# A change to a kernel

A Trainium2 kernel in raw Bass. Each change is traced through the code before it is run; then its result is given, and at the end why.

## The inputs

From the reference program:

~~~python
D_MODEL = 1024
BATCH = 1
SEQ = 512
DEPTH = 2
DEC_BATCH = 8
DEC_SEQ = 4
PAST_LEN = 1024
PAGE_SIZE = 128
D_MIX = D_MODEL
A_WIDTH = D_MIX // 2
A_HD = 64
A_HEADS = A_WIDTH // A_HD
A_KV = 2
A_G = A_HEADS // A_KV
CMP_BLOCK = 64
TOPK = 16
WINDOW = 512
Q_BLOCK = 64
ROPE_THETA = 10000.0
FORCE = float(A_G + 1)
M_WIDTH = D_MIX - A_WIDTH
M_HEADS = 4
M_DV = M_WIDTH // M_HEADS
M_DK = M_DV // 2
M_CHUNK = 64
D_FF = ((8 * D_MODEL) // 3 + 127) // 128 * 128
CONV_W = 3
EPS = 1e-6
IN_SPLITS = (A_HEADS * A_HD, 2 * A_KV * A_HD, 2 * A_KV * A_HD, 2 * A_KV * A_HD, 3 * A_HEADS,
             M_HEADS * M_DK, M_HEADS * M_DK, M_WIDTH, M_WIDTH, 2 * M_HEADS)
IN_WIDTH = sum(IN_SPLITS)
kernel_name = 'nsa_mlstm_convffn_hybrid_step'
F32 = jnp.float32
~~~

The reference program's inputs, by name, type and shape:

~~~text
x_prompt: float32 [1, 512, 1024]
x_sample: float32 [8, 4, 1024]
cache_cmp_kv: float32 [2, 80, 128, 2, 2, 64]
cache_sel_kv: float32 [2, 80, 128, 2, 2, 64]
cache_win_kv: float32 [2, 8, 512, 2, 2, 64]
state_mlstm_C: float32 [2, 8, 4, 64, 128]
state_mlstm_n: float32 [2, 8, 4, 64]
state_mlstm_m: float32 [2, 8, 4]
state_ffn_conv: float32 [2, 8, 2, 2816]
page_table: int32 [8, 8]
c_prompt: float32 [1, 1024]
c_sample: float32 [8, 1024]
norm1_g: float32 [2, 1024]
norm2_g: float32 [2, 1024]
w_mod: float32 [2, 1024, 6144]
b_mod: float32 [2, 6144]
w_in: float32 [2, 1024, 2848]
b_if: float32 [2, 8]
mlstm_norm_g: float32 [2, 512]
w_out: float32 [2, 1024, 1024]
w_up: float32 [2, 1024, 5632]
w_conv: float32 [2, 3, 2816]
b_conv: float32 [2, 2816]
w_down: float32 [2, 2816, 1024]
final_g: float32 [1024]
~~~

## The kernel

This version passes the check below. Parts that the changes do not touch are left out, as marked.

~~~python
import numpy as np
import concourse.bass as bass
from concourse import mybir
from contextlib import ExitStack
D = 1024
SEQ = 512
DEPTH = 2
NB = 8
NT = 4
PAST = 1024
PAGE = 128
N_PHYS = 80
HD = 64
AH = 8
KV = 2
AG = AH // KV
BLK = 64
WINDOW = 512
MH = 4
DK = 64
DV = 128
FF = 2816
EPS = 1e-6
KC = D // 128
TS = NB * NT
TT = SEQ + TS
HALF = TT // 2
PT_ = SEQ // 128
NPG = PAST // PAGE
NEG = -1e30
C_Q, C_KC, C_KS, C_KW, C_G = 0, 512, 768, 1024, 1280
C_MQ, C_MK, C_MV, C_MO, C_IF = 1304, 1560, 1816, 2328, 2840
IN_W = 2848
IN_SLABS = [(512 * i, min(512, IN_W - 512 * i)) for i in range(6)]
FC = FF // 128
U = 16
UPW = 2 + SEQ + NB * (NT + 2)
_NAMES = ["ident", "ones", "causal", "causalT", "cos", "sin", "cmpadd", "cmp01", "ind8", "ind64", "hmask",
          "ind2", "slide", "sum32", "samegroup", "iota", "newadd", "winadd", "tokrow", "hsel", "rowtok",
          "onehot", "samebatch", "inbatch", "inbatchT", "lastT"]
_SEQ_NAMES = ["seg", "pen"]
def shape_constants():
# ... lines 43 to 61 left out
    c["ind64"] = np.tile(ind8[:, :, None, :], (1, 1, 8, 1)).astype(f)
# ... lines 63 to 71 left out
    c["iota"] = np.tile(np.arange(1, 16, dtype=f), (128, 1))
    tb, tt = np.arange(TS) // NT, np.arange(TS) % NT
# ... lines 74 to 90 left out
    c["seg"] = np.tile(seg, (128, 1))
    c["pen"] = np.tile(np.where(seg == 0, NEG, 0).astype(f), (128, 1))
# ... lines 93 to 95 left out
    c["inbatch"] = np.tile((np.arange(NB)[:, None] == tb[None, :]).astype(f)[None], (128, 1, 1))
# ... lines 97 to 103 left out
_WIDTHS = [a.shape[1] for a in shape_constants()][:len(_NAMES)]
def trunk_program(nc, A, O):
    F = mybir.dt.float32
    FR = mybir.dt.float32r
    I32 = mybir.dt.int32
    ACT = mybir.ActivationFunctionType
    ALU = mybir.AluOpType
    X = mybir.AxisListType.X
# ... lines 112 to 114 left out
    with ctx:
        def sb(name, shape, dt=F):
            return ctx.enter_context(nc.sbuf_tensor(name, shape, dt))
        rounded = {}
        def sb_both(name, shape):
            t = sb(name, shape)
            n = 4 * int(np.prod(shape[1:]))
            rounded[name] = nc.alloc_sbuf_tensor_at(name + "_r", shape, FR, offset=nc.sbuf_base - n)
            return t
        def fr(a):
            return bass.AP(tensor=rounded[a.tensor.name], offset=a.offset, ap=a.ap)
        cst = sb("shape_constants", [128, sum(_WIDTHS)])
        at, K = 0, {}
# ... lines 128 to 131 left out
        def view(name, pattern, **kw):
            return K[name].rearrange(pattern, **kw)
        cos, sin = view("cos", "p (t d) -> p t d", t=5), view("sin", "p (t d) -> p t d", t=5)
        xT = sb("xT", [128, KC, TT])
        xnT = sb_both("xnT", [128, KC, TT])
        NSLAB = 3
        slab = [sb_both(f"slab{i}", [128, 4096]) for i in range(NSLAB)]
        big = sb_both("big", [128, 12288])
# ... lines 140 to 142 left out
        work = sb_both("work", [128, 10496])
# ... lines 144 to 153 left out
        RT = sb("RT", [128, 5, 4, MH])
# ... lines 155 to 157 left out
        ps = [ctx.enter_context(nc.psum_tensor(f"ps{i}", [128, 512], F)) for i in range(8)]
        class carve:
            def __init__(self, region):
                self.r, self.at = region, 0
            def __call__(self, *shape):
                n = int(np.prod(shape))
                a = self.r[:, self.at:self.at + n]
                self.at += n
                assert self.at <= self.r.shape[1], (self.at, self.r.shape)
                if len(shape) == 1:
                    return a
                names = "abcd"[:len(shape)]
                return a.rearrange(f"p ({' '.join(names)}) -> p {' '.join(names)}",
                                   **{names[i]: shape[i] for i in range(1, len(shape))})
# ... lines 172 to 181 left out
        E, W = w(1280), w(1280)
# ... lines 183 to 191 left out
        TH = w(12, SEQ)
        qs, Pb, PTb = w(2, SEQ), w(2, SEQ), w(2, SEQ)
# ... lines 194 to 197 left out
        nmax, den = w(U), w(U)
        rg = w(2)
        w = carve(work)
        KT = w(2, 1024)
# ... lines 202 to 210 left out
        spg = [paged((slab[1], slab[2], slab[0], big)[b // 2][:, 2048 * (b % 2):2048 * (b % 2) + 2048]) for b in range(NB)]
        wpg = [paged(big[:, 4096 + 1024 * b:4096 + 1024 * b + 1024]) for b in range(NB)]
        w = carve(big)
        Cst, nst, Cnew = w(NB * MH, DV), w(NB * MH), w(NB * MH, DV)
        nnew, decayb = w(NB * MH), w(NB * MH)
        w = carve(work)
        Qm, kwb, Es, Ws = w(NB, TS), w(NB, DK), w(TS), w(TS)
        hs, hs2, h_small = w(512), w(512), w(32)
# ... lines 219 to 233 left out
        w.at = 2 * TT
        up = w(2, UPW)
        cwt, cbias, tail_g = w(6), w(2), w(TS)
        hiX = w(KC, TT)
        ulrow = w(FF)
        csrow = ulrow
        passed = ctx.enter_context(nc.semaphore("register_waits_passed"))
        def stand_alone(eng):
            eng.sem_inc(passed, 1)
        class Signal:
            def __init__(self, name, per_iter, trips=1, credit=0):
                self.sem = ctx.enter_context(nc.semaphore(name))
                self.name, self.per_iter, self.trips, self.credit = name, per_iter, trips, credit
            def at(self, k, L=0, j=0):
                k = k + self.credit
                assert not isinstance(k, int) or k >= 1, self.name
                return L * (self.per_iter * self.trips) + j * self.per_iter + k
        sig = Signal
        N_FENCE = 15
        stage_done = ctx.enter_context(nc.semaphore("stage_done"))
        def stage_end(n, L):
            return L * (4 * N_FENCE) + 4 * n
        PRO_LOADS = 16 * 6
        pro_silu, pro_ct = ctx.enter_context(nc.semaphore("c_silu")), ctx.enter_context(nc.semaphore("c_transposed"))
        pro_xt = ctx.enter_context(nc.semaphore("x_transposed"))
        pro_copy_p, pro_copy_s = ctx.enter_context(nc.semaphore("x_copied_prompt")), ctx.enter_context(nc.semaphore("x_copied_decode"))
        load_in = ctx.enter_context(nc.semaphore("prologue_loaded"))
# ... lines 261 to 263 left out
        stored = ctx.enter_context(nc.semaphore("outputs_stored"))
        STAGES = [("mod", (4, 4, 4)), ("in", (2, 2, 2)), ("pages", (1, 1, 1)), ("out", (1, 1, 0)), ("ffn", (5, 6, 6))]
        PARTS = {"mod": 1, "in": 1, "pages": 0, "out": 1, "ffn": 2}
# ... lines 267 to 273 left out
        slab_in = [ctx.enter_context(nc.semaphore(f"slab{s}_loaded")) for s in range(NSLAB)]
        slab_out = [ctx.enter_context(nc.semaphore(f"slab{s}_used")) for s in range(NSLAB)]
        def slab_loads(stage, i, L, j=0):
            s, m = i % NSLAB, PARTS[stage]
            return L * (16 * dmas[s]) + j * (16 * m) + 16 * (first_dma[stage, s] + m * (i // NSLAB + 1))
        mod_acc, mod_copy = sig("mod_accumulated", 3, 4), sig("mod_part_copied", 3, 4)
        rows_in = ctx.enter_context(nc.semaphore("layer_rows_loaded"))
        ROWS_PER_LAYER = 16 * 10
        rows_tr = sig("rows_transposed", 1)
        NRM = {}
        for nm in ("n1", "n2"):
            NRM[nm] = dict(sq=sig(nm + "_squared", KC), used=sig(nm + "_square_summed", KC),
                           var=sig(nm + "_var", 1), root=sig(nm + "_sqrt", 1), xr=sig(nm + "_scaled", KC))
        N_IN = 6 * 5
        IN_ORDER = [n for i in range(6) for n in ([5 * i, 5 * i - 1] if i else [0]) + [5 * i + t for t in (1, 2, 3)]] + [N_IN - 1]
        dp_acc, dp_copy = sig("decode_parts_accumulated", 6), sig("decode_parts_copied", 6)
        in_acc = sig("in_accumulated", N_IN)
# ... lines 291 to 314 left out
        cpg_in = [ctx.enter_context(nc.semaphore(f"cmp_pages{s}_loaded")) for s in range(2)]
        spg_in = [ctx.enter_context(nc.semaphore(f"sel_pages{g}_loaded")) for g in range(NB // 2)]
        wpg_in = [ctx.enter_context(nc.semaphore(f"win_rows{j}_loaded")) for j in range(2)]
# ... lines 318 to 327 left out
        st_in = ctx.enter_context(nc.semaphore("decode_state_loaded"))
# ... lines 329 to 334 left out
        cv_in, cv_t = ctx.enter_context(nc.semaphore("conv_history_loaded")), sig("history_transposed", 1)
        NG = 5
        u_acc, g_acc, u_cp = sig("u_accumulated", FC), sig("gate_accumulated", FC), sig("u_copied", FC)
        u_cv, u_si, u_h = sig("conv_done", FC, credit=2), sig("silu_done", FC), sig("hidden_done", FC, credit=1)
        w_hi, w_lo, h_hi, h_lo = sig("up_w_high", FC), sig("up_w_low", FC), sig("hidden_high", FC), sig("hidden_low", FC)
        x_hi, x_lo = sig("x_high", KC), sig("x_low", KC)
        d_hi, d_lo = sig("down_w_high", 2 * (NG + 1)), sig("down_w_low", 2 * (NG + 1))
        y_acc, y_add = sig("down_accumulated", 8 * (NG + 1)), sig("down_added", 8 * (NG + 1), credit=2)
        ul_t, ul_c = sig("tail_transposed", FC), sig("tail_copied", FC)
        block = ctx.enter_context(nc.Block())
        @block.sync
        def _(sp):
# ... lines 347 to 354 left out
            with sp.Fori(0, DEPTH) as L:
                def pages(dst, src, b, sem):
                    for p in range(NPG):
                        pg = sp.value_load(pages_sb[0:1, NPG * b + p:NPG * b + p + 1], min_val=0, max_val=N_PHYS - 1)
                        sp.dma_start(dst[:, p, :], src[bass.ds(pg + L * N_PHYS, 1)].squeeze(0)).then_inc(sem, 16)
                def load(stage, i, copies, j=0):
                    s = i % NSLAB
                    sp.wait_ge(slab_out[s], L * uses[s] + j + (first_use[stage, s] + i // NSLAB) + 1)
                    for dst, src in copies:
                        sp.dma_start(dst, src).then_inc(slab_in[s], 16)
                def sl(i, n, wd):
                    return slab[i % NSLAB][:, 0:n * wd].rearrange("p (k n) -> p k n", k=n)
# ... lines 367 to 392 left out
                def up_copies(c, q):
                    dst = slab[(1, 0)[c]][:, :]
                    dst = dst.rearrange("p (k h n) -> p k h n", k=8, h=2)
                    return [(dst[:, :, h, :], wup[L, :, :, h, q]) for h in range(2)]
                def down_copies(row, n):
                    dst = slab[2][:, 0:2 * n * D].rearrange("p (k n) -> p k n", n=D)
                    return [(dst[:, n * i:n * i + n, :], wdn[L, :, row(n * i), :]) for i in range(2)]
# ... lines 400 to 406 left out
        def _(pe):
            mm, tr = nc.tensor.matmul, nc.tensor.transpose
            def idn(n):
                return ident[0:n, 0:n]
# ... lines 411 to 424 left out
            def norm_sums(S, L=0, frees=None):
                for k in range(KC):
                    pe.wait_ge(S["sq"].sem, S["sq"].at(k + 1, L))
                    for b in range(2):
                        ins = mm(ps[b][:, 0:HALF], ones, sq[:, k % 2, HALF * b:HALF * b + HALF],
                                 start=k == 0, stop=k == KC - 1)
                        if frees is not None and k == 0 and b == 0:
                            ins.then_inc(slab_out[frees], 1)
                    ins.then_inc(S["used"].sem, 1)
            with pe.Fori(0, DEPTH) as L:
# ... lines 435 to 443 left out
                    def part(i):
                        pe.wait_ge(slab_in[i % NSLAB], slab_loads("mod", i, L, j))
                        wv = slab[i][:, :].rearrange("p (k n) -> p k n", k=8)
                        for r in range(2):
                            for q in range(4):
                                k = 4 * r + q
                                ins = mm(ps[i][32 * q:32 * q + 32, :], cT[:, k, :], wv[:, k, :], start=r == 0,
                                         stop=r == 1, tile_position=(0, 32 * q), skip_group_check=True)
                                if k == 0 and i == 1:
                                    ins.then_inc(slab_out[0], 1)
                        ins.then_inc(mod_acc.sem, 1)
                    def gather(i):
                        pe.wait_ge(mod_copy.sem, mod_copy.at(i + 1, L, j))
                        for c in range(4):
                            ins = mm(ps[7][:, bass.ds(j * 108 + 36 * i + 9 * c, 9)], modp[:, i, 128 * c:128 * c + 128],
                                     sel9, start=True, stop=True)
                        if i < 2:
                            ins.then_inc(slab_out[i + 1], 1)
# ... lines 462 to 474 left out
                def bank_free(n):
                    if n >= 8:
                        m = n - 8
                        copied = in_act if m % 2 == 0 else in_dve
                        pe.wait_ge(copied.sem, copied.at(m // 2 + 1, L))
                def sum_parts(i):
                    n, cw = 5 * i + 4, IN_SLABS[i][1]
                    pe.wait_ge(dp_copy.sem, dp_copy.at(i + 1, L))
                    mm(ps[n % 8][0:TS, 0:cw], K["sum32"], dpart[:, i % 2, 0:cw], start=True, stop=True).then_inc(in_acc.sem, 1)
# ... lines 484 to 508 left out
                def block_means(b):
                    pe.wait_ge(cpg_in[b % 2], L * (4 * 16 * NPG) + 16 * NPG * (b // 2 + 1))
                    for p in range(NPG):
                        mm(ps[6][:, 16 * b + 2 * p:16 * b + 2 * p + 2], cpg[b % 2][:, p, 0:128], K["ind2"], start=True, stop=True)
                    for p in range(NPG):
                        r = 16 * (b % 4) + 2 * p
                        ins = mm(ps[7][0:64, 256 + 128 * (b // 4):384 + 128 * (b // 4)], K["slide"][:, 62 - r:126 - r],
                                 cpg[b % 2][:, p, 128:256], start=b % 4 == 0 and p == 0, stop=b % 4 == 3 and p == NPG - 1)
                    ins.then_inc(d_cm.sem, 1)
# ... lines 518 to 547 left out
                for t in range(5):
                    M = 128 if t < 4 else TS
# ... lines 550 to 634 left out
                with pe.Fori(0, 4) as j:
                    units = [(hh, br, t) for hh in range(2) for br in range(2) for t in range(PT_)]
                    def scores(u):
                        hh, br, t = units[u]
                        mm(ps[u % 3][:, 0:128 * t + 128], qs[0:64, hh, 128 * t:128 * t + 128],
                                   TH[0:64, 8 + 2 * br + hh, 0:128 * t + 128], start=True, stop=True).then_inc(a_s.sem, 1)
                    def turn(u):
                        t = units[u][2]
                        pe.wait_ge(a_exp.sem, a_exp.at(u + 1, L, j))
                        for i in range(t + 1):
                            ins = tr(ps[3 + u % 2][:, 128 * i:128 * i + 128], Pb[:, u % 2, 128 * i:128 * i + 128], ident)
                        ins.then_inc(a_t.sem, 1)
                    def values(u):
                        hh, br, t = units[u]
                        pe.wait_ge(a_tc.sem, a_tc.at(u + 1, L, j))
                        if u >= 2:
                            pe.wait_ge(a_acc.sem, a_acc.at(u - 1, L, j))
                        c = (C_KS, C_KW)[br] + 128 + HD * hh
                        for i in range(t + 1):
                            ins = mm(ps[5 + u % 2][:, 0:HD], PTb[:, u % 2, 128 * i:128 * i + 128], proj[:, i, c:c + HD],
                                     start=i == 0, stop=i == t)
                        ins.then_inc(a_pv.sem, 1)
                    pe.wait_ge(q_stage.sem, q_stage.at(1, L, j))
                    pe.wait_ge(g_stage.sem, g_stage.at(1, L, j))
                    scores(0)
                    scores(1)
                    for u in range(U):
                        turn(u)
                        if u + 2 < U:
                            scores(u + 2)
                        if u >= 1:
                            values(u - 1)
                    values(U - 1)
# ... lines 668 to 805 left out
                for c in range(8):
                    i = c // 4
                    if c % 4 == 0:
                        pe.wait_ge(slab_in[i % NSLAB], slab_loads("out", i, L))
                    if c >= 4:
                        pe.wait_ge(o_add.sem, o_add.at(c - 3, L))
                    wv = slab[i][:, :].rearrange("p (k n) -> p k n", k=8)
                    for k in range(KC):
                        for b in range(2):
                            ins = mm(ps[2 * (c % 4) + b][:, 0:HALF], wv[:, k, 128 * (c % 4):128 * (c % 4) + 128],
                                     xnT[:, k, HALF * b:HALF * b + HALF], start=k == 0, stop=k == KC - 1)
                            if c == 4 and k == 0 and b == 0:
                                ins.then_inc(slab_out[0], 1)
                    ins.then_inc(o_acc.sem, 1)
                pe.drain().then_inc(stage_done, 1)
                pe.wait_ge(stage_done, stage_end(13, L))
# ... lines 822 to 831 left out
                def up(q, half, first=False, frees=None):
                    lo = slab[1 - q // 2][:, :].rearrange("p (k h n) -> p k h n", k=8, h=2)
                    cc = 128 * (q % 2)
                    for k in range(KC):
                        if first:
                            pe.wait_ge(x_lo.sem, x_lo.at(k + 1, L))
                        wh, wl = fr(hiU[:, q % 2, k, half, :]), fr(lo[:, k, half, cc:cc + 128])
                        for n, (wt, x) in enumerate(((wh, hiX), (wh, xnT), (wl, hiX))):
                            for b in range(2):
                                ins = mm(ps[2 * half + b][:, 0:HALF], wt, fr(x[:, k, HALF * b:HALF * b + HALF]),
                                         start=k == 0 and n == 0, stop=k == KC - 1 and n == 2)
                                if frees is not None and k == 0 and n == 0 and b == 0:
                                    ins.then_inc(slab_out[frees], 1)
                    ins.then_inc((u_acc, g_acc)[half].sem, 1)
                def down(n_k, g=0, frees=None):
                    pe.wait_ge(h_lo.sem, h_lo.at(n_k + 4 * g, L))
                    pe.wait_ge(d_lo.sem, d_lo.at(2 + 2 * g, L))
                    lo = slab[2][:, :].rearrange("p (k n) -> p k n", n=D)
                    for c in range(8):
                        pe.wait_ge(y_add.sem, y_add.at(c - 1 + 8 * g, L))
                        for k in range(n_k):
                            wh, wl = fr(hiD[:, k, 128 * c:128 * c + 128]), fr(lo[:, k, 128 * c:128 * c + 128])
                            for n, (wt, x) in enumerate(((wh, hiH), (wh, hid), (wl, hiH))):
                                for b in range(2):
                                    ins = mm(ps[4 + 2 * (c % 2) + b][:, 0:HALF], wt, fr(x[:, k, HALF * b:HALF * b + HALF]),
                                             start=k == 0 and n == 0, stop=k == n_k - 1 and n == 2)
                                    if frees is not None and c == 0 and k == 0 and n == 0 and b == 0:
                                        ins.then_inc(slab_out[frees], 1)
                        ins.then_inc(y_acc.sem, 1)
                    pe.drain().then_inc(slab_out[2], 1)
                pe.wait_ge(w_lo.sem, w_lo.at(1, L))
                up(0, 0, first=True)
                with pe.Fori(0, NG) as j:
# ... lines 865 to 874 left out
                    down(4, j)
                pe.wait_ge(u_h.sem, u_h.at(4 * NG, L))
                up(0, 1)
                pe.wait_ge(w_lo.sem, w_lo.at(FC, L))
# ... lines 879 to 892 left out
            for n in range(10):
                t, hf = n // 2, n % 2
                M = 128 if t < 4 else TS
# ... lines 896 to 900 left out
        def bc(ap, axis, n):
            a = ap.unsqueeze(axis)
            shape = list(a.shape)
            shape[axis] = n
            return a.to_broadcast(shape)
# ... lines 906 to 908 left out
        def _(act):
            A_ = nc.scalar.activation
# ... lines 911 to 916 left out
            def norm_act(S, L=0):
                for k in range(KC):
                    if k >= 2:
                        act.wait_ge(S["used"].sem, S["used"].at(k - 1, L))
                    A_(sq[:, k % 2, :], xT[:, k, :], ACT.Square).then_inc(S["sq"].sem, 1)
                act.wait_ge(S["var"].sem, S["var"].at(1, L))
                A_(rstd[:, :], rstd[:, :], ACT.Sqrt).then_inc(S["root"].sem, 1)
            def modulate(S, shift, L):
                for k in range(KC):
                    act.wait_ge(S["xr"].sem, S["xr"].at(k + 1, L))
                    A_(xnT[:, k, 0:SEQ], xnT[:, k, 0:SEQ], ACT.Identity, bias=modT[:, shift + k, 0:1],
                       scale=scale_n[:, k, 0:1])
            with act.Fori(0, DEPTH) as L:
# ... lines 930 to 944 left out
                for at, n in enumerate(IN_ORDER):
                    i, t = divmod(n, 5)
                    c0, cw = IN_SLABS[i]
                    if n % 2 == 0:
                        M = 128 if t < 4 else TS
# ... lines 950 to 987 left out
                for h in range(MH):
# ... lines 989 to 996 left out
                    act.wait_ge(ml_num.sem, ml_num.at(h + 1, L))
                    A_(Cp[0:64, h, :], ps[5][0:64, 0:DV + 1], ACT.Copy).then_inc(ml_Cc.sem, 1)
                act.wait_ge(d_cm.sem, d_cm.at(NB, L))
                A_(KmTd[:, :, :].rearrange("p b n -> p (b n)"), ps[6][:, 0:128], ACT.Copy)
# ... lines 1001 to 1009 left out
                act.wait_ge(cm_sub.sem, cm_sub.at(1, L))
                A_(cS, cS, ACT.Exp).then_inc(cm_exp.sem, 1)
                act.wait_ge(cm_o.sem, cm_o.at(1, L))
                for t in range(PT_):
# ... lines 1014 to 1017 left out
                with act.Fori(0, 4) as j:
                    def exp(u):
                        nk = 128 * (u % 4) + 128
                        act.wait_ge(a_max.sem, a_max.at(u + 1, L, j))
                        if u >= 2:
                            act.wait_ge(a_t.sem, a_t.at(u - 1, L, j))
                        A_(Pb[:, u % 2, 0:nk], ps[u % 3][:, 0:nk], ACT.Exp, bias=nmax[:, u:u + 1],
                                     accum_out=den[:, u:u + 1]).then_inc(a_exp.sem, 1)
                    def copy(u):
                        nk = 128 * (u % 4) + 128
                        act.wait_ge(a_t.sem, a_t.at(u + 1, L, j))
                        if u >= 2:
                            act.wait_ge(a_pv.sem, a_pv.at(u - 1, L, j))
                        A_(PTb[:, u % 2, 0:nk], ps[3 + u % 2][:, 0:nk], ACT.Copy).then_inc(a_tc.sem, 1)
                    A_(qs[0:64, 0, :], TH[0:64, bass.ds(j, 1), :].squeeze(1), ACT.Copy)
                    A_(qs[0:64, 1, :], TH[0:64, bass.ds(j + 4, 1), :].squeeze(1), ACT.Copy).then_inc(q_stage.sem, 1)
                    exp(0)
                    for u in range(U):
# ... lines 1036 to 1041 left out
                for n in range(8):
                    act.wait_ge(mx_t.sem, mx_t.at(n + 1, L))
                    A_(xnT[:, n, 0:SEQ], ps[n % 4][:, :], ACT.Copy).then_inc(mx_c.sem, 1)
                act.drain().then_inc(stage_done, 1)
                act.wait_ge(stage_done, stage_end(9, L))
                stand_alone(act)
                for j in range(2):
                    act.wait_ge(d_csub.sem, d_csub.at(1, L, j))
                    A_(imp[:, 0:16], ps[4][:, 0:16], ACT.Exp, bias=small[:, 0:1], accum_out=small[:, 1:2]).then_inc(d_cexp.sem, 1)
                    for n in range(8):
                        act.wait_ge(d_kt.sem, d_kt.at(n + 1, L, j))
# ... lines 1053 to 1072 left out
                for h in range(MH):
                    act.wait_ge(ms_E.sem, ms_E.at(h + 1, L))
                    A_(Es[0:TS, :], Es[0:TS, :], ACT.Exp, bias=RT[0:TS, 4, 0, h:h + 1]).then_inc(ms_W.sem, 1)
                act.wait_ge(hs_var.sem, hs_var.at(1, L))
                A_(h_small[0:TS, 8:12], h_small[0:TS, 8:12], ACT.Sqrt).then_inc(hs_root.sem, 1)
# ... lines 1078 to 1080 left out
                act.drain().then_inc(stage_done, 1)
                act.wait_ge(stage_done, stage_end(12, L))
                stand_alone(act)
                act.drain().then_inc(stage_done, 1)
                act.wait_ge(stage_done, stage_end(13, L))
                stand_alone(act)
                norm_act(NRM["n2"], L)
# ... lines 1088 to 1091 left out
                def split_w(q, cd, wait=True):
                    src = slab[1 - q % 4 // 2][:, :].rearrange("p (k h n) -> p k h n", k=8, h=2)
                    cc = 128 * (q % 2)
                    if wait:
                        act.wait_ge(g_acc.sem, g_acc.at(cd - 1, L))
                    A_(fr(hiU[:, q % 2, :, :, :]), src[:, :, :, cc:cc + 128], ACT.Copy).then_inc(w_hi.sem, 1)
                def u_chunk(s, cd):
                    act.wait_ge(u_acc.sem, u_acc.at(cd + 1, L))
                    act.wait_ge(u_cv.sem, u_cv.at(cd - 1, L))
                    A_(up[:, s, 2:2 + HALF], ps[0][:, 0:HALF], ACT.Copy)
                    A_(up[:, s, 2 + HALF:2 + SEQ], ps[1][:, 0:SEQ - HALF], ACT.Copy)
                    A_(up[:, s, 2 + SEQ:UPW].rearrange("p (b t) -> p b t", b=NB)[:, :, 2:],
                       ps[1][:, SEQ - HALF:HALF].rearrange("p (b t) -> p b t", b=NB), ACT.Copy).then_inc(u_cp.sem, 1)
                    act.wait_ge(u_cv.sem, u_cv.at(cd + 1, L))
                    A_(cv[:, s, 0:UPW - 2], cv[:, s, 0:UPW - 2], ACT.Silu, bias=cbias[:, s:s + 1]).then_inc(u_si.sem, 1)
                def split_h(q, cd):
                    act.wait_ge(u_h.sem, u_h.at(cd + 1, L))
                    A_(fr(hiH[:, q, :]), hid[:, q, :], ACT.Copy).then_inc(h_hi.sem, 1)
                def split_down(part, n_k):
                    A_(fr(hiD[:, n_k * part:n_k * part + n_k, :]),
                       slab[2][:, n_k * D * part:n_k * D * (part + 1)].rearrange("p (k n) -> p k n", k=n_k), ACT.Copy
                       ).then_inc(d_hi.sem, 1)
                act.wait_ge(slab_in[1], slab_loads("ffn", 1, L))
                split_w(0, 0, False)
                for k in range(KC):
                    A_(fr(hiX[:, k, :]), xnT[:, k, :], ACT.Copy).then_inc(x_hi.sem, 1)
                split_w(1, 1, False)
                with act.Fori(0, NG) as j:
# ... lines 1120 to 1145 left out
            for n in range(10):
                M = 128 if n < 8 else TS
# ... lines 1148 to 1150 left out
        def _(dve):
            V = nc.vector
# ... lines 1153 to 1163 left out
            def norm_rstd(S, L=0):
                dve.wait_ge(S["used"].sem, S["used"].at(KC, L))
                ts_(rstd[:, 0:HALF], ps[0][:, 0:HALF], 1.0 / D, EPS, ALU.mult, ALU.add)
                ts_(rstd[:, HALF:TT], ps[1][:, 0:HALF], 1.0 / D, EPS, ALU.mult, ALU.add).then_inc(S["var"].sem, 1)
                dve.wait_ge(S["root"].sem, S["root"].at(1, L))
                V.reciprocal(rstd[:, :], rstd[:, :])
                drain()
            def norm_dve(S, norm, scale, shift, L):
                stt(scale_n[:, :, :], modT[:, scale:scale + KC, :], 1.0, bc(colsA[:, norm:norm + KC], 2, 9), ALU.add, ALU.mult)
                norm_rstd(S, L)
                for k in range(KC):
                    tt(xnT[:, k, :], xT[:, k, :], rstd[:, :], ALU.mult).then_inc(S["xr"].sem, 1)
                drain()
                d = xnT[:, :, SEQ:TT].rearrange("p k (b t) -> p k b t", b=NB)
                tt(d, d, bc(scale_n[:, :, 1:9], 3, NT), ALU.mult)
                drain()
                tt(d, d, bc(modT[:, shift:shift + KC, 1:9], 3, NT), ALU.add)
            with dve.Fori(0, DEPTH) as L:
# ... lines 1182 to 1196 left out
                for at, n in enumerate(IN_ORDER):
                    i, t = divmod(n, 5)
                    c0, cw = IN_SLABS[i]
                    if n % 2 == 1:
                        M = 128 if t < 4 else TS
# ... lines 1202 to 1262 left out
                def rope_prompt(c, nh, t0, t1):
                    rope(proj[:, t0:t1, c:c + 64 * nh].rearrange("p t (h d) -> p t h d", h=nh), 128, nh, cos[:, t0:t1, :],
                         sin[:, t0:t1, :], t1 - t0)
                def rope_decode(c, nh):
                    rope(proj_s[:, c:c + 64 * nh].rearrange("p (t h d) -> p t h d", t=1, h=nh), TS, nh, cos[0:TS, 4:5, :],
                         sin[0:TS, 4:5, :], 1)
# ... lines 1269 to 1345 left out
                drain()
                tt(c4, c4, bc(smv, 3, 8), ALU.subtract).then_inc(cm_sub.sem, 1)
                dve.wait_ge(cm_exp.sem, cm_exp.at(1, L))
                tt(c4, c4, bc(view("cmp01", "p (t n) -> p t n", t=PT_), 2, AH), ALU.mult)
# ... lines 1350 to 1365 left out
                with dve.Fori(0, 4) as j:
                    def maxed(u):
                        t = u % 4
                        s = ps[u % 3]
                        dve.wait_ge(a_s.sem, a_s.at(u + 1, L, j))
                        tt(s[:, 128 * t:128 * t + 128], s[:, 128 * t:128 * t + 128], K["causal"], ALU.add)
                        drain()
                        red(nmax[:, u:u + 1], s[:, 0:128 * t + 128], X, ALU.max, negate=True).then_inc(a_max.sem, 1)
                    def added(u):
                        hh, br, t = u // 8, u // 4 % 2, u % 4
                        dve.wait_ge(a_pv.sem, a_pv.at(u + 1, L, j))
                        V.reciprocal(rg[:, 0:1], den[:, u:u + 1])
                        drain()
                        tt(rg[:, 1:2], rg[:, 0:1], gnow[:, t, hh, br:br + 1], ALU.mult)
                        drain()
                        o_ = proj[:, t, bass.ds(j * 64 + 256 * hh, HD)]
                        stt(o_, ps[5 + u % 2][:, 0:HD], rg[:, 1:2], o_, ALU.mult, ALU.add).then_inc(a_acc.sem, 1)
# ... lines 1383 to 1386 left out
                    drain()
                    maxed(0)
                    maxed(1)
                    for u in range(U):
                        if u + 2 < U:
                            maxed(u + 2)
                        if u >= 1:
                            added(u - 1)
                    added(U - 1)
# ... lines 1396 to 1528 left out
                drain()
                ts_(h_small[0:TS, 8:12], h_small[0:TS, 4:8], 1.0 / DV, EPS, ALU.mult, ALU.add).then_inc(hs_var.sem, 1)
                dve.wait_ge(hs_root.sem, hs_root.at(1, L))
                V.reciprocal(h_small[0:TS, 12:16], h_small[0:TS, 8:12])
# ... lines 1533 to 1546 left out
                stand_alone(dve)
                def residual(cx, lo, hi, mod):
                    x_ = xT[:, cx, :].squeeze(1) if not isinstance(cx, int) else xT[:, cx, :]
                    gp = modT[:, mod, 0:1] if isinstance(cx, int) else modT[:, mod, 0:1].squeeze(1)
                    gs = modT[:, mod, 1:9] if isinstance(cx, int) else modT[:, mod, 1:9].squeeze(1)
                    tmp = tail_g
                    tt(tmp.rearrange("p (b t) -> p b t", b=NB), hi[:, SEQ - HALF:HALF].rearrange("p (b t) -> p b t", b=NB),
                       bc(gs, 2, NT), ALU.mult)
                    stt(x_[:, 0:HALF], lo[:, 0:HALF], gp, x_[:, 0:HALF], ALU.mult, ALU.add)
                    stt(x_[:, HALF:SEQ], hi[:, 0:SEQ - HALF], gp, x_[:, HALF:SEQ], ALU.mult, ALU.add)
                    drain()
                    return tt(x_[:, SEQ:TT], x_[:, SEQ:TT], tmp, ALU.add)
                for c in range(8):
                    dve.wait_ge(o_acc.sem, o_acc.at(c + 1, L))
                    residual(c, ps[2 * (c % 4)], ps[2 * (c % 4) + 1], 16 + c).then_inc(o_add.sem, 1)
                    drain()
# ... lines 1563 to 1594 left out
                def hidden(q, cd):
                    s = q % 2
                    dve.wait_ge(u_si.sem, u_si.at(cd + 1, L))
                    dve.wait_ge(g_acc.sem, g_acc.at(cd + 1, L))
                    tt(hid[:, q, 0:HALF], ps[2][:, 0:HALF], cv[:, s, 0:HALF], ALU.mult)
                    tt(hid[:, q, HALF:SEQ], ps[3][:, 0:SEQ - HALF], cv[:, s, HALF:SEQ], ALU.mult)
                    tt(hid[:, q, SEQ:TT].rearrange("p (b t) -> p b t", b=NB),
                       ps[3][:, SEQ - HALF:HALF].rearrange("p (b t) -> p b t", b=NB),
                       cv[:, s, 2 + SEQ:UPW].rearrange("p (b t) -> p b t", b=NB)[:, :, 0:4], ALU.mult).then_inc(u_h.sem, 1)
                def low(dst, hi):
                    return tt(fr(dst), dst, fr(hi).bitcast(F), ALU.subtract)
                def split_w(q, cd):
                    src = slab[1 - q % 4 // 2][:, :].rearrange("p (k h n) -> p k h n", k=8, h=2)
                    cc = 128 * (q % 2)
                    dve.wait_ge(w_hi.sem, w_hi.at(cd + 1, L))
                    low(src[:, :, :, cc:cc + 128], hiU[:, q % 2, :, :, :]).then_inc(w_lo.sem, 1)
                def split_h(q, cd):
                    dve.wait_ge(h_hi.sem, h_hi.at(cd + 1, L))
                    low(hid[:, q, :], hiH[:, q, :]).then_inc(h_lo.sem, 1)
                def split_down(part, n_k, g):
                    dve.wait_ge(d_hi.sem, d_hi.at(2 * g + part + 1, L))
                    low(slab[2][:, n_k * D * part:n_k * D * (part + 1)].rearrange("p (k n) -> p k n", k=n_k),
                        hiD[:, n_k * part:n_k * part + n_k, :]).then_inc(d_lo.sem, 1)
                def add_y(g):
                    for c in range(8):
                        dve.wait_ge(y_acc.sem, y_acc.at(8 * g + c + 1, L))
                        b = 4 + 2 * (c % 2)
                        residual(c, ps[b], ps[b + 1], 40 + c).then_inc(y_add.sem, 1)
                        drain()
                split_w(0, 0)
                for k in range(KC):
                    dve.wait_ge(x_hi.sem, x_hi.at(k + 1, L))
                    low(xnT[:, k, :], hiX[:, k, :]).then_inc(x_lo.sem, 1)
                split_w(1, 1)
                with dve.Fori(0, NG) as j:
# ... lines 1630 to 1650 left out
            for k in range(KC):
                stt(xnT[:, k, :], xT[:, k, :], colsB[:, 88 + k:89 + k], rstd[:, :], ALU.mult, ALU.mult).then_inc(final_xn.sem, 1)
        @block.gpsimd
        def _(pool):
# ... lines 1655 to 1663 left out
            ST_ALL = 16 * (3 + 2 + NB + 1 + NB + 2 + 16 + 2 + 2)
            with pool.Fori(0, DEPTH) as L:
                def put(dst, src):
                    n_st[0] += 16
                    return pool.dma_start(dst, src).then_inc(stored, 16)
                def all_stored():
                    pool.wait_ge(stored, L * ST_ALL + n_st[0])
                    stand_alone(pool)
# ... lines 1672 to 1710 left out
                put(p_C[L].rearrange("o h k v -> k (o h) v"), Cp[0:64, :, 0:DV])
                pool.dma_start(p_n[L].rearrange("o h k -> k (o h)"), Cp[0:64, :, DV], allow_slow_non_contiguous=True).then_inc(stored, 16)
                n_st[0] += 16
                all_stored()
                for n in (6, 7, 8):
                    pool.drain().then_inc(stage_done, 1)
                    pool.wait_ge(stage_done, stage_end(n, L))
                    stand_alone(pool)
                pool.wait_ge(mx_t.sem, mx_t.at(8, L))
                stand_alone(pool)
                by_part = lambda a: a.rearrange("(p i) a k d -> p (i a k d)", i=4)
                for b in range(NB):
                    pool.dma_start(wpg[b].rearrange("p i c -> p (i c)"), by_part(A["cache_win_kv"][L][b])).then_inc(wpg_in[b // 4], 16)
                pool.drain().then_inc(stage_done, 1)
                pool.wait_ge(stage_done, stage_end(9, L))
                stand_alone(pool)
                for b in range(NB):
# ... lines 1728 to 1735 left out
                stand_alone(pool)
                pool.dma_start(Cst[0:64, :, :], A["state_mlstm_C"][L].rearrange("b h k v -> k (b h) v")).then_inc(st_in, 16)
                pool.dma_start(nst[0:64, :], A["state_mlstm_n"][L].rearrange("b h k -> k (b h)"), allow_slow_non_contiguous=True).then_inc(st_in, 16)
                pool.wait_ge(st_in, L * 32 + 32)
                stand_alone(pool)
# ... lines 1741 to 1746 left out
                put(s_C[L].rearrange("b h k v -> k (b h) v"), Cnew[0:64, :, :])
                pool.dma_start(s_n[L].rearrange("b h k -> k (b h)"), nnew[0:64, :], allow_slow_non_contiguous=True).then_inc(stored, 16)
                n_st[0] += 16
                pool.drain().then_inc(stage_done, 1)
# ... lines 1751 to 1774 left out
_INS = ["x_prompt", "x_sample", "cache_cmp_kv", "cache_sel_kv", "cache_win_kv", "state_mlstm_C", "state_mlstm_n",
        "state_mlstm_m", "state_ffn_conv", "page_table", "c_prompt", "c_sample", "norm1_g", "norm2_g", "w_mod", "b_mod",
        "w_in", "b_if", "mlstm_norm_g", "w_out", "w_up", "w_conv", "b_conv", "w_down", "final_g"]
_KVS = (2, KV, HD)
_OUTS = [(1, SEQ, D), (NB, NT, D), (DEPTH, 1, SEQ) + _KVS, (DEPTH, 1, SEQ) + _KVS, (DEPTH, 1, SEQ) + _KVS,
# ... lines 1780 to 1782 left out
def kernel(**inputs):
# ... lines 1784 to 1789 left out
    for name in _INS:
        a = _np.ascontiguousarray(inputs[name])
        arrays[f"in_{name}"] = a
        args[name] = nc.dram_tensor(f"in_{name}", a.shape, _mybir.dt.from_np(a.dtype), kind="ExternalInput").ap()
    c = _np.ascontiguousarray(_np.concatenate(shape_constants(), axis=1))
    arrays["in_shape_constants"] = c
    args["shape_constants"] = nc.dram_tensor("in_shape_constants", c.shape, _mybir.dt.float32, kind="ExternalInput").ap()
    outs = [nc.dram_tensor(f"out_{i}", s, _mybir.dt.float32, kind="ExternalOutput").ap() for i, s in enumerate(_OUTS)]
# ... lines 1798 to 1801 left out
~~~

## The check

Each version is built for the chip and then run in the instruction-level simulator with its race detector on. The run must end, and the outputs must be finite and agree with the reference within bounds. A version can fail by a data race, a semaphore race, a deadlock, NaN or inf, wrong values, a read of memory that it has not written, or a refusal by the build. The simulator fills memory that was never written with NaN and refuses most reads of bytes that still belong to an earlier tile.

## Change 1, to the kernel above

~~~diff
--- before.py
+++ after.py
@@ -211,8 +211,10 @@
         spg = [paged((slab[1], slab[2], slab[0], big)[b // 2][:, 2048 * (b % 2):2048 * (b % 2) + 2048]) for b in range(NB)]
         wpg = [paged(big[:, 4096 + 1024 * b:4096 + 1024 * b + 1024]) for b in range(NB)]
         w = carve(big)
-        Cst, nst, Cnew = w(NB * MH, DV), w(NB * MH), w(NB * MH, DV)
-        nnew, decayb = w(NB * MH), w(NB * MH)
+        Cst, Cnew = w(NB * MH, DV), w(NB * MH, DV)
+        w = carve(work)
+        w.at = 10000
+        nst, nnew, decayb = w(NB * MH), w(NB * MH), w(NB * MH)
         w = carve(work)
         Qm, kwb, Es, Ws = w(NB, TS), w(NB, DK), w(TS), w(TS)
         hs, hs2, h_small = w(512), w(512), w(32)
@@ -235,6 +237,7 @@
         up = w(2, UPW)
         cwt, cbias, tail_g = w(6), w(2), w(TS)
         hiX = w(KC, TT)
+        hiO = [big[:, a:a + 4096].rearrange("p (k n) -> p k n", k=8) for a in (8192, 0)]
         ulrow = w(FF)
         csrow = ulrow
         passed = ctx.enter_context(nc.semaphore("register_waits_passed"))
@@ -284,6 +287,7 @@
         for nm in ("n1", "n2"):
             NRM[nm] = dict(sq=sig(nm + "_squared", KC), used=sig(nm + "_square_summed", KC),
                            var=sig(nm + "_var", 1), root=sig(nm + "_sqrt", 1), xr=sig(nm + "_scaled", KC))
+        SBANK = (0, 1, 2, 7)
         N_IN = 6 * 5
         IN_ORDER = [n for i in range(6) for n in ([5 * i, 5 * i - 1] if i else [0]) + [5 * i + t for t in (1, 2, 3)]] + [N_IN - 1]
         dp_acc, dp_copy = sig("decode_parts_accumulated", 6), sig("decode_parts_copied", 6)
@@ -337,8 +341,8 @@
         u_acc, g_acc, u_cp = sig("u_accumulated", FC), sig("gate_accumulated", FC), sig("u_copied", FC)
         u_cv, u_si, u_h = sig("conv_done", FC, credit=2), sig("silu_done", FC), sig("hidden_done", FC, credit=1)
         w_hi, w_lo, h_hi, h_lo = sig("up_w_high", FC), sig("up_w_low", FC), sig("hidden_high", FC), sig("hidden_low", FC)
-        x_hi, x_lo = sig("x_high", KC), sig("x_low", KC)
-        d_hi, d_lo = sig("down_w_high", 2 * (NG + 1)), sig("down_w_low", 2 * (NG + 1))
+        x_hi, x_lo = sig("inputs_high", 2 * KC), sig("inputs_low", 2 * KC)
+        d_hi, d_lo = sig("out_down_w_high", 2 + 2 * (NG + 1)), sig("out_down_w_low", 2 + 2 * (NG + 1))
         y_acc, y_add = sig("down_accumulated", 8 * (NG + 1)), sig("down_added", 8 * (NG + 1), credit=2)
         ul_t, ul_c = sig("tail_transposed", FC), sig("tail_copied", FC)
         block = ctx.enter_context(nc.Block())
@@ -636,7 +640,7 @@
                     units = [(hh, br, t) for hh in range(2) for br in range(2) for t in range(PT_)]
                     def scores(u):
                         hh, br, t = units[u]
-                        mm(ps[u % 3][:, 0:128 * t + 128], qs[0:64, hh, 128 * t:128 * t + 128],
+                        mm(ps[SBANK[u % 4]][:, 0:128 * t + 128], qs[0:64, hh, 128 * t:128 * t + 128],
                                    TH[0:64, 8 + 2 * br + hh, 0:128 * t + 128], start=True, stop=True).then_inc(a_s.sem, 1)
                     def turn(u):
                         t = units[u][2]
@@ -658,10 +662,11 @@
                     pe.wait_ge(g_stage.sem, g_stage.at(1, L, j))
                     scores(0)
                     scores(1)
+                    scores(2)
                     for u in range(U):
                         turn(u)
-                        if u + 2 < U:
-                            scores(u + 2)
+                        if u + 3 < U:
+                            scores(u + 3)
                         if u >= 1:
                             values(u - 1)
                     values(U - 1)
@@ -806,16 +811,21 @@
                 for c in range(8):
                     i = c // 4
                     if c % 4 == 0:
-                        pe.wait_ge(slab_in[i % NSLAB], slab_loads("out", i, L))
+                        pe.wait_ge(d_lo.sem, d_lo.at(i + 1, L))
                     if c >= 4:
                         pe.wait_ge(o_add.sem, o_add.at(c - 3, L))
-                    wv = slab[i][:, :].rearrange("p (k n) -> p k n", k=8)
+                    cc = 128 * (c % 4)
+                    lo = slab[i][:, :].rearrange("p (k n) -> p k n", k=8)
                     for k in range(KC):
-                        for b in range(2):
-                            ins = mm(ps[2 * (c % 4) + b][:, 0:HALF], wv[:, k, 128 * (c % 4):128 * (c % 4) + 128],
-                                     xnT[:, k, HALF * b:HALF * b + HALF], start=k == 0, stop=k == KC - 1)
-                            if c == 4 and k == 0 and b == 0:
-                                ins.then_inc(slab_out[0], 1)
+                        if c == 0:
+                            pe.wait_ge(x_lo.sem, x_lo.at(k + 1, L))
+                        wh, wl = fr(hiO[i][:, k, cc:cc + 128]), fr(lo[:, k, cc:cc + 128])
+                        for n, (wt, x) in enumerate(((wh, hiX), (wh, xnT), (wl, hiX))):
+                            for b in range(2):
+                                ins = mm(ps[2 * (c % 4) + b][:, 0:HALF], wt, fr(x[:, k, HALF * b:HALF * b + HALF]),
+                                         start=k == 0 and n == 0, stop=k == KC - 1 and n == 2)
+                                if c == 4 and k == 0 and n == 0 and b == 0:
+                                    ins.then_inc(slab_out[0], 1)
                     ins.then_inc(o_acc.sem, 1)
                 pe.drain().then_inc(stage_done, 1)
                 pe.wait_ge(stage_done, stage_end(13, L))
@@ -834,7 +844,7 @@
                     cc = 128 * (q % 2)
                     for k in range(KC):
                         if first:
-                            pe.wait_ge(x_lo.sem, x_lo.at(k + 1, L))
+                            pe.wait_ge(x_lo.sem, x_lo.at(KC + k + 1, L))
                         wh, wl = fr(hiU[:, q % 2, k, half, :]), fr(lo[:, k, half, cc:cc + 128])
                         for n, (wt, x) in enumerate(((wh, hiX), (wh, xnT), (wl, hiX))):
                             for b in range(2):
@@ -845,7 +855,7 @@
                     ins.then_inc((u_acc, g_acc)[half].sem, 1)
                 def down(n_k, g=0, frees=None):
                     pe.wait_ge(h_lo.sem, h_lo.at(n_k + 4 * g, L))
-                    pe.wait_ge(d_lo.sem, d_lo.at(2 + 2 * g, L))
+                    pe.wait_ge(d_lo.sem, d_lo.at(4 + 2 * g, L))
                     lo = slab[2][:, :].rearrange("p (k n) -> p k n", n=D)
                     for c in range(8):
                         pe.wait_ge(y_add.sem, y_add.at(c - 1 + 8 * g, L))
@@ -1021,7 +1031,7 @@
                         act.wait_ge(a_max.sem, a_max.at(u + 1, L, j))
                         if u >= 2:
                             act.wait_ge(a_t.sem, a_t.at(u - 1, L, j))
-                        A_(Pb[:, u % 2, 0:nk], ps[u % 3][:, 0:nk], ACT.Exp, bias=nmax[:, u:u + 1],
+                        A_(Pb[:, u % 2, 0:nk], ps[SBANK[u % 4]][:, 0:nk], ACT.Exp, bias=nmax[:, u:u + 1],
                                      accum_out=den[:, u:u + 1]).then_inc(a_exp.sem, 1)
                     def copy(u):
                         nk = 128 * (u % 4) + 128
@@ -1081,6 +1091,12 @@
                 act.drain().then_inc(stage_done, 1)
                 act.wait_ge(stage_done, stage_end(12, L))
                 stand_alone(act)
+                for i in range(2):
+                    act.wait_ge(slab_in[i], slab_loads("out", i, L))
+                    A_(fr(hiO[i]), slab[i][:, :].rearrange("p (k n) -> p k n", k=8), ACT.Copy).then_inc(d_hi.sem, 1)
+                    if i == 0:
+                        for k in range(KC):
+                            A_(fr(hiX[:, k, :]), xnT[:, k, :], ACT.Copy).then_inc(x_hi.sem, 1)
                 act.drain().then_inc(stage_done, 1)
                 act.wait_ge(stage_done, stage_end(13, L))
                 stand_alone(act)
@@ -1366,7 +1382,7 @@
                 with dve.Fori(0, 4) as j:
                     def maxed(u):
                         t = u % 4
-                        s = ps[u % 3]
+                        s = ps[SBANK[u % 4]]
                         dve.wait_ge(a_s.sem, a_s.at(u + 1, L, j))
                         tt(s[:, 128 * t:128 * t + 128], s[:, 128 * t:128 * t + 128], K["causal"], ALU.add)
                         drain()
@@ -1387,9 +1403,10 @@
                     drain()
                     maxed(0)
                     maxed(1)
+                    maxed(2)
                     for u in range(U):
-                        if u + 2 < U:
-                            maxed(u + 2)
+                        if u + 3 < U:
+                            maxed(u + 3)
                         if u >= 1:
                             added(u - 1)
                     added(U - 1)
@@ -1556,6 +1573,15 @@
                     stt(x_[:, HALF:SEQ], hi[:, 0:SEQ - HALF], gp, x_[:, HALF:SEQ], ALU.mult, ALU.add)
                     drain()
                     return tt(x_[:, SEQ:TT], x_[:, SEQ:TT], tmp, ALU.add)
+                def low(dst, hi):
+                    return tt(fr(dst), dst, fr(hi).bitcast(F), ALU.subtract)
+                for i in range(2):
+                    dve.wait_ge(d_hi.sem, d_hi.at(i + 1, L))
+                    low(slab[i][:, :].rearrange("p (k n) -> p k n", k=8), hiO[i]).then_inc(d_lo.sem, 1)
+                    if i == 0:
+                        for k in range(KC):
+                            dve.wait_ge(x_hi.sem, x_hi.at(k + 1, L))
+                            low(xnT[:, k, :], hiX[:, k, :]).then_inc(x_lo.sem, 1)
                 for c in range(8):
                     dve.wait_ge(o_acc.sem, o_acc.at(c + 1, L))
                     residual(c, ps[2 * (c % 4)], ps[2 * (c % 4) + 1], 16 + c).then_inc(o_add.sem, 1)
@@ -1601,8 +1627,6 @@
                     tt(hid[:, q, SEQ:TT].rearrange("p (b t) -> p b t", b=NB),
                        ps[3][:, SEQ - HALF:HALF].rearrange("p (b t) -> p b t", b=NB),
                        cv[:, s, 2 + SEQ:UPW].rearrange("p (b t) -> p b t", b=NB)[:, :, 0:4], ALU.mult).then_inc(u_h.sem, 1)
-                def low(dst, hi):
-                    return tt(fr(dst), dst, fr(hi).bitcast(F), ALU.subtract)
                 def split_w(q, cd):
                     src = slab[1 - q % 4 // 2][:, :].rearrange("p (k h n) -> p k h n", k=8, h=2)
                     cc = 128 * (q % 2)
@@ -1612,7 +1636,7 @@
                     dve.wait_ge(h_hi.sem, h_hi.at(cd + 1, L))
                     low(hid[:, q, :], hiH[:, q, :]).then_inc(h_lo.sem, 1)
                 def split_down(part, n_k, g):
-                    dve.wait_ge(d_hi.sem, d_hi.at(2 * g + part + 1, L))
+                    dve.wait_ge(d_hi.sem, d_hi.at(2 * g + part + 3, L))
                     low(slab[2][:, n_k * D * part:n_k * D * (part + 1)].rearrange("p (k n) -> p k n", k=n_k),
                         hiD[:, n_k * part:n_k * part + n_k, :]).then_inc(d_lo.sem, 1)
                 def add_y(g):
@@ -1623,7 +1647,7 @@
                         drain()
                 split_w(0, 0)
                 for k in range(KC):
-                    dve.wait_ge(x_hi.sem, x_hi.at(k + 1, L))
+                    dve.wait_ge(x_hi.sem, x_hi.at(KC + k + 1, L))
                     low(xnT[:, k, :], hiX[:, k, :]).then_inc(x_lo.sem, 1)
                 split_w(1, 1)
                 with dve.Fori(0, NG) as j:
@@ -1716,12 +1740,12 @@
                     pool.drain().then_inc(stage_done, 1)
                     pool.wait_ge(stage_done, stage_end(n, L))
                     stand_alone(pool)
+                pool.drain().then_inc(stage_done, 1)
                 pool.wait_ge(mx_t.sem, mx_t.at(8, L))
                 stand_alone(pool)
                 by_part = lambda a: a.rearrange("(p i) a k d -> p (i a k d)", i=4)
                 for b in range(NB):
                     pool.dma_start(wpg[b].rearrange("p i c -> p (i c)"), by_part(A["cache_win_kv"][L][b])).then_inc(wpg_in[b // 4], 16)
-                pool.drain().then_inc(stage_done, 1)
                 pool.wait_ge(stage_done, stage_end(9, L))
                 stand_alone(pool)
                 for b in range(NB):
~~~

### Trace

1. Hunks in order.
   - `nst`, `nnew`, `decayb` move from `big` to `work` 10000..10096. `Cst` is `big` 0..4096 and `Cnew` is 4096..8192.
   - `hiO` names `big` 8192..12288 and 0..4096.
   - `SBANK = (0, 1, 2, 7)` is added.
   - `x_hi`/`x_lo` become 16 per layer, `d_hi`/`d_lo` 14.
   - Scores rotate over four PSUM banks on PE, ACT and DVE, issued three ahead.
   - The output projection becomes three float32r products from `hiO`, `hiX`, `xnT` and the slabs. FFN waits shift by `KC` or 2.
   - ACT gains the high parts between fences 12 and 13. DVE gains the low parts, with `low` defined earlier.
   - Pool's fence-9 drain moves above the `mx_t` wait and the `wpg` loads.

2. Carve. `Cst` is 32*128 = 4096 columns and so is `Cnew`, so they end at 8192. `hiO[0]` starts at 8192 and does not touch `Cnew`. `hiO[1]` lies on `Cst`, which is load data for the state update. In the old layout `Cnew` ended at 8224 and `nnew` sat above it, inside today's `hiO[0]`; the move separates them. Three 32-column pieces end at 10096, below 10496.

3. Does 10000..10096 meet another live carve of `work`? Printed sizes of the state stage: `Qm` 256, `kwb` 512, `Es`, `Ws` 64, `hs`, `hs2`, `h_small` 1056, in all 1888; lines 219 to 233 are left out. If the FFN carve is also on `work`, it runs from 1088: `up` 1124 to 2212, 40 to 2252, `hiX` 8*544 = 4352 to 6604, `ulrow` to 9420. None of these reaches 10000. The attention carve and `KT`'s neighbours (lines 194 to 210) are partly unseen. The `nst` load follows a Pool `stand_alone` whose wait lies in left-out lines 1728 to 1735, so the last reader of those bytes cannot be shown. This stays a residual risk.

4. Score banks. PE issues `scores(0..2)` into 0, 1, 2. Trip 0: `turn(0)` waits `a_exp` 1, then `scores(3)` writes bank 7. Trip 1: `turn(1)` waits `a_exp` 2, then `scores(4)` writes bank 0, last read by exp(0). Trip 12 issues `scores(15)` in bank 7, last read by exp(11), and `turn(12)` waited for 13. Trips 13 to 15 issue none. In the next `j`, bank 0 was last read by exp(12), covered by `turn(15)` waiting for 16. ACT and DVE index the same `SBANK[u % 4]`.

5. Does bank 7 carry something else here? Transposes use 3 and 4, values 5 and 6. Earlier `block_means` writes 7 and signals `d_cm`; ACT waits for all `NB` of them well before the head loop. PE waits `q_stage` and `g_stage` before any score. The Trainium skill's PSUM page says the ScalarE and VectorE queues are strict FIFO, and both stage signals come from those queues after the compressed branch. The exact reader of bank 7 is in left-out lines, but a reader on either engine stands ahead of the corresponding signal.

6. Can the deeper lead deadlock? DVE trip 0 runs `maxed(3)`, needing `scores(3)`, needing exp(0), needing `maxed(0)`, already issued. Middle trip u = 6: PE's `values(5)` waits `a_acc.at(4)`, which is `added(3)` in DVE trip 4. That trip first does `maxed(7)`, needing `scores(7)` from PE trip 4. All are earlier. DVE's `added(5)` in trip 6 follows `maxed(9)`, whose score PE issues before `values(5)`. Last: `added(15)` waits `values(15)`, issued after the loop. No cycle appears. `nmax` and `den` have one column per u, and the next `j` cannot score before ACT's new `q_stage`.

7. Output projection, ACT side. After fence 12 ACT waits `slab_in[0]`, writes `fr(hiO[0])` (`d_hi` 1), copies eight `hiX` chunks (`x_hi` 1..8), waits `slab_in[1]`, writes `hiO[1]` (`d_hi` 2). `big`, `slab` and `xnT` are made by `sb_both`, and `hiX` already passes through `fr` in the FFN, so every `fr` name exists. `wpg` and `Cst` use of `big` belongs to stages before fence 12.

8. DVE side. It waits `d_hi` 1 before subtracting in place in `slab[0]`, so ACT's read is finished. Each `xnT` chunk waits `x_hi` k+1 before being overwritten. `slab[1]` waits `d_hi` 2. `d_lo` therefore reaches 1, then 2 after the `xnT` chunks. `low` is the same form as before, a two-input VectorE instruction wholly in SBUF, every operand starting at partition 0, so the quadrant hang described by the Trainium skill's VectorE page does not arise.

9. PE side. c = 0 waits `d_lo` 1 and `x_lo` k+1 per k; c = 4 waits `d_lo` 2 and `o_add` 1. Each bank starts at k = 0, n = 0 and stops at k = 7, n = 2, one group per bank. For c = 4..7 the bank was drained by `o_add` c-3. `slab_out[0]` is raised on the first matmul of c = 4, after all slab 0 matmuls; the tensor-engine page states that matmuls complete in order. ACT and DVE access to slab 0 precedes `d_lo` 1, which PE has passed, so the next load into slab 0 is ordered after them too.

10. Does reusing `hiX` or `tail_g` clash? `residual` writes `tail_g` just below `hiX`, with no overlap. The FFN rewrites `hiX` only after ACT passes fence 13, which PE reaches after its drain. `xnT` is rewritten by `norm_dve` for n2, also after that fence.

11. Counts. Per layer `x_hi` is 8 + 8, and FFN waits `KC + k + 1` run 9..16. `d_hi` is 2 + 12; `split_down` waits 2g + part + 3, from 3 to 14 at g = 5, part 1. `down` waits 4 + 2g: 4 at g = 0, 14 at g = 5. All agree with `2 + 2 * (NG + 1)` = 14, so layer 1 starts at the right offset.

12. Pool fence. Pool has passed fence 8 (32 in layer 0) before its new drain, so its increment counts toward 36 and can satisfy no earlier wait that lacked an engine. Others may pass fence 9 before the `wpg` DMAs are issued. They carry `wpg_in` for their consumers. The writes still wait for `mx_t` 8, which closes the read of `proj` by the transposes. PE's `mx_t` does not depend on Pool, so no cycle forms.

13. The `nnew` store now reads `work`. Its columns lie above 9420, and `all_stored` counts it in `n_st`.

14. Weighing: the changed protocols close on printed waits, and splitting into high and low keeps the value within fp32-like accuracy. The riskiest new access is ACT writing `hiO` over `big`, closed by `act.wait_ge(stage_done, stage_end(12, L))` and the `Cnew` bounds. The remaining doubt is the small state at `work` 10000, where a race would be the likely failure. A pass is expected.

Verdict before the run: it passes the check (chance of passing: 80 in 100).

### Result

The version passed the check.

## Why change 1 passed

A near version deadlocked:

~~~text
DeadlockException: Deadlock detected!
simulate(): machine quiescent with 48 timeline(s) still parked — deadlock:
  core 0 I-4498: parked on SemWait { wait: SyncWait { sync_type: semaphore, id: 247, ant_name: Some("inputs_low"), wait_mode: sem_ge_reg, wait_value: None, wait_reg: Some("PE_tmp_3289") }, receive_overhead_ns: 29 }
  core 0 I-4517: par
~~~

From that version to this one:

~~~diff
--- before.py
+++ after.py
@@ -819,5 +819,5 @@
                     for k in range(KC):
                         if c == 0:
-                            pe.wait_ge(x_lo.sem, x_lo.at(KC + k + 1, L))
+                            pe.wait_ge(x_lo.sem, x_lo.at(k + 1, L))
                         wh, wl = fr(hiO[i][:, k, cc:cc + 128]), fr(lo[:, k, cc:cc + 128])
                         for n, (wt, x) in enumerate(((wh, hiX), (wh, xnT), (wl, hiX))):
@@ -1581,5 +1581,5 @@
                     if i == 0:
                         for k in range(KC):
-                            dve.wait_ge(x_hi.sem, x_hi.at(KC + k + 1, L))
+                            dve.wait_ge(x_hi.sem, x_hi.at(k + 1, L))
                             low(xnT[:, k, :], hiX[:, k, :]).then_inc(x_lo.sem, 1)
                 for c in range(8):
~~~

The easiest place to break is the shared counters. `x_hi` and `x_lo` became `sig("inputs_high", 2 * KC)` and `sig("inputs_low", 2 * KC)`, so the output projection uses counts 1 to 8 of each layer and the FFN uses 9 to 16. `x_lo.at(k + 1, L)` on PE and `x_hi.at(k + 1, L)` on DVE take the first half; `KC + k + 1` belongs to the FFN waits.

In the near version both output waits began at 9. ACT raises `x_hi` only to 8, drains, then waits at `stage_end(13, L)`. DVE waits for `x_hi` 9, so it raises no `x_lo`. PE's first wait, k = 0 at c = 0, is for `x_lo` 9. PE drains into fence 13 only after that projection, so ACT cannot reach the FFN copies that would raise the ninth count.

The message names PE parked on `inputs_low` with a register value, which is this wait. DVE's park on `inputs_high` is likely among the entries cut off.

The deciding rule follows from the code: a wait may ask only for counts whose increments do not themselves depend on that wait being passed. The simulator pass shows that the cycle is gone there; no chip run is shown.

The trace in hindsight. The forecast was right. Step 9 decided it, with steps 7, 8 and 11: eight `x_hi` increments, eight `x_hi` waits on DVE and eight `x_lo` waits on PE that start at 1, and FFN waits from 9 to 16.

Step 3 (the earlier readers of `work` 10000 to 10096) and step 5 (the `g_stage` signal and the bank 7 reader) rest on left-out lines. Step 7's placing of `wpg` and `Cst` before fence 12, and step 12's remarks on `mx_t`, go beyond what is printed.

The pass settles those doubts for the simulator's run and its race detector. It settles nothing about the chip.

To carry over. When one semaphore's per-layer count is widened to serve two stages, check that each stage waits only for its own share, and that no earlier wait asks for increments placed behind a fence which the waiting engine must itself reach.
